# A change to a kernel

A Trainium2 kernel in Tile. Each change is traced through the code before it is run; then its result is given, and at the end why.

## The inputs

From the reference program:

~~~python
D_MODEL = 2048
BATCH = 1
SEQ = 256
DEPTH = 1
DA_HEADS = 8
DA_HEAD_DIM = 64
DA_V_DIM = 2 * DA_HEAD_DIM
NSA_HEADS = 16
NSA_KV_GROUPS = 4
NSA_HEADS_PER_GROUP = NSA_HEADS // NSA_KV_GROUPS
NSA_HEAD_DIM = 64
CMP_BLOCK = 32
CMP_STRIDE = 16
CMP_HIDDEN = 256
SLC_BLOCK = 64
SLC_TOPK = 16
N_LOCAL_BLOCKS = 2
WINDOW = 512
Q_BLOCK = 128
REL_BUCKETS = 32
REL_MAX_DIST = 128
REL_HEADS = DA_HEADS + NSA_HEADS
PEER_HEADS = 8
PEER_NKEYS = 128
PEER_EXPERTS = PEER_NKEYS * PEER_NKEYS
PEER_KEY_DIM = 128
PEER_TOPK = 16
PEER_CHUNK = 128
DN_ALPHA = (2 * DEPTH) ** 0.25
DN_BETA = (8 * DEPTH) ** -0.25
LN_EPS = 1e-5
NEG = -1e30
FORCE_SCORE = 1e4
DA_QK_W = DA_HEADS * 2 * DA_HEAD_DIM
DA_V_W = DA_HEADS * DA_V_DIM
NSA_Q_W = NSA_HEADS * NSA_HEAD_DIM
NSA_KV_W = NSA_KV_GROUPS * NSA_HEAD_DIM
NSA_GATE_W = 3 * NSA_HEADS
IN_SIZES = (DA_QK_W, DA_QK_W, DA_V_W, NSA_Q_W, NSA_KV_W, NSA_KV_W, NSA_KV_W, NSA_KV_W, NSA_KV_W, NSA_KV_W, NSA_GATE_W, D_MODEL, D_MODEL)
~~~

The reference program's inputs, by name, type and shape:

~~~text
x: float32 [1, 256, 2048]
w_in: float32 [1, 2048, 9776]
da_lam_q: float32 [1, 2, 64]
da_lam_k: float32 [1, 2, 64]
da_subln_g: float32 [1, 128]
cmp_pe_k: float32 [1, 32, 64]
cmp_w1_k: float32 [1, 2048, 256]
cmp_w2_k: float32 [1, 256, 64]
cmp_pe_v: float32 [1, 32, 64]
cmp_w1_v: float32 [1, 2048, 256]
cmp_w2_v: float32 [1, 256, 64]
w_branch_da: float32 [1, 1024, 2048]
w_branch_nsa: float32 [1, 1024, 2048]
w_out: float32 [1, 2048, 2048]
ln1_g: float32 [1, 2048]
ln1_b: float32 [1, 2048]
peer_wq: float32 [1, 2048, 1024]
peer_subkey1: float32 [1, 128, 64]
peer_subkey2: float32 [1, 128, 64]
peer_u: float32 [1, 16384, 2048]
peer_v: float32 [1, 16384, 2048]
ln2_g: float32 [1, 2048]
ln2_b: float32 [1, 2048]
rel_bias: float32 [32, 24]
~~~

## The kernel

This version passes the check below. Parts that the changes do not touch are left out, as marked.

~~~python
import math
from contextlib import ExitStack
import numpy as np
import concourse.bass as bass
import concourse.tile as tile
from concourse import mybir
from concourse._compat import with_exitstack
F32 = mybir.dt.float32
F32R = mybir.dt.float32r
F16 = mybir.dt.float16
BF16 = mybir.dt.bfloat16
U32 = mybir.dt.uint32
I32 = mybir.dt.int32
AF = mybir.ActivationFunctionType
OP = mybir.AluOpType
AX = mybir.AxisListType
PSUM = bass.MemoryType.PSUM
DRAM = bass.MemoryType.DRAM
S = 256
D = 2048
KT = 16
HALF = 1024
ALPHA = 2.0 ** 0.25
EPS = 1e-5
BIG = 3.0e38
NEG = -1e30
NCB = 15
NCAND = 50
I2 = 128
GSCALE = 2.0 ** 14
GCOST = 1.05
WARM = 12
CHUNKS = (
    ("qd0", "T", 512), ("qd1", "T", 512), ("kd0", "T", 512), ("kd1", "T", 512),
    ("vd0", "N", 512), ("vd1", "N", 512), ("cc", "T", 512), ("kk", "T", 512),
    ("qn0", "T", 512), ("qn1", "T", 512), ("vm0", "N", 280), ("vm1", "N", 280),
    ("g0", "T", 512), ("g1", "T", 512), ("g2", "T", 512), ("g3", "T", 512),
    ("g4", "T", 512), ("g5", "T", 512), ("g6", "T", 512), ("g7", "T", 512),
)
CAND_SEGS = ((0, 1, 16), (1, 1, 8), (2, 1, 5), (3, 1, 4), (4, 1, 3), (5, 3, 2), (8, 8, 1))
def dap(t, offset, ap):
    return bass.AP(tensor=t.tensor, offset=t.offset + offset, ap=ap)
class Stream:
    def __init__(self, nc, pool, nraw, nsplit):
        self.nc = nc
        self.pool = pool
        self.nraw = nraw
        self.nsplit = nsplit
        self.jobs = []
        self.raw = {}
# ... lines 51 to 55 left out
        self.depth = 2
        self.share = False
    def add(self, src, width, kind="split", dest=None, into=None):
        self.jobs.append((src, width, kind, dest, into))
    def load_to(self, n):
        while self.loaded < min(n, len(self.jobs)):
            src, width, _, _, t = self.jobs[self.loaded]
            if t is None:
                t = self.pool.tile([128, HALF], F32, name="raw", bufs=self.nraw)
            self.nc.sync.dma_start(t[:, :width], src)
            self.raw[self.loaded] = t
            self.loaded += 1
    def split_upto(self, n, sub=None):
        sub = sub or self.nc.vector
        while self.split_to < min(n, len(self.jobs), self.cap or n):
            i = self.split_to
            self.load_to(i + 1)
            _, width, kind, dest, _ = self.jobs[i]
            raw = self.raw.pop(i)
            if kind == "split":
                his, los = [], []
                nb = 1 if width <= 512 else 2
                w = width // nb
                for b in range(nb):
                    hi = self.pool.tile([128, 512], F32R, name="hi", bufs=self.nsplit)
                    lo = self.pool.tile([128, 512], F32R, name="lo", bufs=self.nsplit)
                    r = raw[:, b * w:b * w + w]
                    self.nc.scalar.copy(hi[:, :w], r)
                    (self.nc.gpsimd if self.share and b else sub).tensor_tensor(lo[:, :w], r, hi[:, :w].bitcast(F32), op=OP.subtract)
                    his.append(hi[:, :w])
                    los.append(lo[:, :w])
                self.parts[i] = (his, los)
            elif kind == "dest":
                hv, lv = dest()
                self.nc.scalar.copy(hv, raw[:, :width])
                sub.tensor_tensor(lv, raw[:, :width], hv.bitcast(F32), op=OP.subtract)
                self.parts[i] = None
            else:
                self.parts[i] = (raw,)
            self.split_to += 1
    def take(self):
        i = self.pos
        self.pos += 1
        self.split_upto(i + 1)
        return self.parts.pop(i)
    def ahead(self):
        self.split_upto(self.pos + self.depth)
        self.load_ahead()
    def load_ahead(self):
        n, free = self.split_to, self.nraw
        while n < len(self.jobs) and (free or self.jobs[n][4] is not None):
            free -= self.jobs[n][4] is None
            n += 1
        self.load_to(n)
@with_exitstack
def block_kernel(ctx, tc, x, xT, w_in, rel_bias, onehot, lamq, lamk, subln_g, pe, w1, w2k, w2v, cmask,
                 wbda, wbnsa, wout, ln1_gT, ln1_bT, ln1_g, ln1_b, wq, subk, u, v, ln2_g, ln2_b, out):
    nc = tc.nc
    V, A, PE, GP = nc.vector, nc.scalar, nc.tensor, nc.gpsimd
    ctx.enter_context(tc.manual_schedule())
    const = ctx.enter_context(tc.tile_pool(name="const", bufs=1))
    stream = ctx.enter_context(tc.tile_pool(name="stream", bufs=3))
    dram = ctx.enter_context(tc.tile_pool(name="dram", bufs=1, space=DRAM))
    psctx = ExitStack()
    ps = psctx.enter_context(tc.tile_pool(name="ps", bufs=1, space=PSUM))
    W = Stream(nc, stream, 3, 6)
# ... lines 122 to 124 left out
    state = {"c": 0.0}
    def flush(every=False):
        for q in (deferred, late) if every else (deferred,):
            for f in q:
                f()
            q.clear()
    def step(fn, credit=1.0):
        part = W.take()
        flush()
        now, late[:] = list(late), []
        state["c"] = min(state["c"] + credit, 2.0)
        post = None
        while credit and slots and state["c"] > 0 and post is None:
            cost, pre, post = slots.pop(0)
            state["c"] -= cost
            if pre:
                pre()
        for f in now:
            f()
        W.ahead()
        fn(*(part or ()))
        if post:
            post()
    def drain():
        flush(True)
        while slots:
            _, pre, post = slots.pop(0)
            if pre:
                pre()
            if post:
                post()
            flush()
    def bg(cost, pre, post=None):
        slots.append((cost, pre, post))
    def bank(name, bufs):
        return ps.tile([128, 512], F32, name=name, bufs=bufs)
    def mm(o, a, b, start, stop):
        PE.matmul(o, a, b, start=start, stop=stop, skip_group_check=True)
    def mm_T(bk, his, los, mh, ml, k0, klast):
        for a, (h, l) in enumerate(zip(his, los)):
            k = k0 + a
            for cb in range(4):
                o = bk[cb // 2][:, 256 * (cb % 2):256 * (cb % 2) + 256]
                cs = slice(128 * cb, 128 * cb + 128)
                mm(o, h[:, cs], mh[:, k, :], k == 0 and cb % 2 == 0, False)
                mm(o, h[:, cs], ml[:, k, :], False, False)
                mm(o, l[:, cs], mh[:, k, :], False, k == klast)
    def mm_N(bk, his, los, sh, sl, k0, tiles, kfirst=0, klast=15):
        for a, (h, l) in enumerate(zip(his, los)):
            k = k0 + a
            for t in tiles:
                ts = slice(128 * t, 128 * t + 128)
                mm(bk[t], sh[:, k, ts], h, k == kfirst, False)
                mm(bk[t], sh[:, k, ts], l, False, False)
                mm(bk[t], sl[:, k, ts], h, False, k == klast)
    def halves(pair):
        return [[t[:, 0:512], t[:, 512:1024]] for t in pair]
    def identity(pool):
        t = pool.tile([128, 128], F32, name="ident")
        GP.memset(t, 0.0)
        GP.affine_select(out=t, in_=t, compare_op=OP.not_equal, fill=1.0, base=0,
                         pattern=[[-1, 128]], channel_multiplier=1)
        return t
    eps = const.tile([128, 1], F32, name="eps")
    V.memset(eps, EPS)
    bias_d = dram.tile([24, 383], F32, name="bias_d")
    h_d = dram.tile([128, 2, D], F32, name="h_d")
    act_d = dram.tile([I2 // 2, 128, 512], F32, name="act_d")
    pL = ExitStack()
    lp = pL.enter_context(tc.tile_pool(name="lp", bufs=1))
    ident = identity(lp)
    warm = bank("tp", 1)
    for _ in range(WARM):
        mm(warm[:, 0:128], ident, ident, True, True)
    pX = ExitStack()
    xp = pX.enter_context(tc.tile_pool(name="xp", bufs=1))
    pA = ExitStack()
    xhi = xp.tile([128, KT, S], F32R, name="xhi")
    xlo = xp.tile([128, KT, S], F32R, name="xlo")
    def x_job(k, n):
        W.add(dap(xT, k * S, [[KT * S, 128], [1, n * S]]), n * S, "dest",
              lambda: [t[:, k:k + n, :].rearrange("p a b -> p (a b)") for t in (xhi, xlo)],
              xraw[:, k * S:(k + n) * S])
        plan.append(("x", None, 0, 0, n // 4))
    xraw = lp.tile([128, KT * S], F32, name="gn")
    plan = []
    off = 0
    for name, form, width in CHUNKS:
        for j in range(8):
# ... lines 214 to 219 left out
            else:
                if name == "qd0" and j % 2 == 0:
                    x_job(2 * j, 4)
                W.add(dap(w_in, off, [[2 * width, 128], [1, 2 * width]]), 2 * width)
# ... lines 224 to 233 left out
    for n in range(4):
        for j in range(8):
            W.add(dap(wout, (n * 8 + j) * 128 * 1024, [[1024, 128], [1, 1024]]), 1024,
                  *(("dest", lambda j=j: hold[j]) if n == 3 and j < 6 else ()))
    for n in range(2):
        for j in range(8):
            W.add(dap(wq, (n * 8 + j) * 128 * 1024, [[1024, 128], [1, 1024]]), 1024,
                  *(("dest", lambda: hold["q"]) if n == 0 and j == 3 else ()))
    for i2 in range(I2):
        for j in range(2):
            W.add(dap(u, (2 * i2 + j) * 128 * 1024, [[1024, 128], [1, 1024]]), 1024)
    W.load_ahead()
    ap_ = pA.enter_context(tc.tile_pool(name="attn", bufs=1))
    early = lp.tile([128, 4096], F32, name="gd")
    relb = ap_.tile([64, 24], F32, name="relb")
# ... lines 249 to 253 left out
    def bias_mm():
        bps = bank("lg", 2)
        PE.matmul(bps[0:24, 0:383], relb, oneh, start=True, stop=True)
        deferred.append(lambda: V.tensor_copy(brow, bps[0:24, 0:383]))
# ... lines 258 to 262 left out
    def bcast(dst, src, n):
        GP.dma_start(dst, dap(src, 0, [[0, 128], [1, n]]))
    lq = early[:, 768:896]
    lk = early[:, 896:1024]
    gsub = ap_.tile([128, 128], F32, name="gsub")
# ... lines 268 to 270 left out
    cm = ap_.tile([128, 2, 2, NCB], F32, name="cm")
    GP.dma_start(cm, cmask)
    pet = ap_.tile([128, 2, 16], F32, name="pet")
    GP.dma_start(pet, pe)
    w2ks = ap_.tile([128, 2, 128], F32, name="w2ks")
    w2vs = ap_.tile([128, 2, 64], F32, name="w2vs")
# ... lines 277 to 279 left out
    nlam = ap_.tile([128, 1], F32, name="nlam")
    lsum = ap_.tile([128, 2], F32, name="lsum")
    lam_init = 0.8 - 0.6 * math.exp(0.0)
    def lam():
        V.tensor_tensor(lq, lq, lk, op=OP.mult)
        V.tensor_reduce(out=lsum, in_=lq.rearrange("p (a b) -> p a b", a=2), op=OP.add, axis=AX.X)
        A.activation(lsum, lsum, AF.Exp)
        V.tensor_tensor(nlam, lsum[:, 1:2], lsum[:, 0:1], op=OP.subtract)
        V.tensor_scalar(nlam, nlam, -lam_init, None, op0=OP.add)
    bg(1, lam)
    qdT = ap_.tile([128, 8, S], F32, name="qdT")
    kdT = ap_.tile([128, 8, S], F32, name="kdT")
    qs = [ap_.tile([128, 8, S], F32R, name=f"qs{i}") for i in range(2)]
    vd = ap_.tile([128, 2, 1024], F32, name="vd")
    khi = ap_.tile([128, 4, 2, S], F32R, name="khi")
    klo = ap_.tile([128, 4, 2, S], F32R, name="klo")
    vm = ap_.tile([128, 2, 560], F32, name="vm")
    cT = early[:, 1024:2048].rearrange("p (a s) -> p a s", a=4)
    AT = [early[:, 2048 + 1024 * i:2048 + 1024 * i + 960].rearrange("p (a g c) -> p a g c", a=16, g=4)
# ... lines 299 to 301 left out
    hidK = ap_.tile([128, 2, 4, NCB], F32, name="hidK")
    hidV = ap_.tile([128, 2, 4, 4, 32], F32, name="hidV")
    kcT = ap_.tile([128, 4, 2, 16], F32, name="kcT")
    vcb = ap_.tile([128, 4, 256], F32, name="vcb")
    on = lp.tile([128, 2, D], F32, name="r1")
# ... lines 307 to 309 left out
    gsig = ap_.tile([128, 2, 48], F32, name="gsig")
# ... lines 311 to 313 left out
    def evac_T(name, acc, *bs):
        for b in bs:
            src = acc[b].rearrange("p (a s) -> p a s", a=2)
            if name in ("qd0", "qd1"):
                k = 4 * int(name[2]) + 2 * b
# ... lines 319 to 331 left out
            elif name[0] == "g":
                nm = "gd" if name[1] < "4" else "gn"
                if nm not in gt:
                    gt[nm] = lp.tile([128, KT, S], F32, name=nm)
# ... lines 336 to 345 left out
            else:
                A.copy(cT[:, 2 * b:2 * b + 2, :], src)
        if name == "cc" and 1 in bs:
            for i, (kv, g) in enumerate([(kv, g) for kv in range(2) for g in range(4)]):
                slots.insert(i, (0.6, lambda kv=kv, g=g: build_AT(kv, g), None))
            for kv in range(2):
                slots.insert(8 + kv, (1.0, lambda kv=kv: split_AT(kv), None))
    def evac_N(name, width, acc):
        for t in range(2):
            dst = vd if name[1] == "d" else vm
            k = int(name[2]) * width
            A.copy(dst[:, t, k:k + width], acc[t][:, :width])
        if name == "vm1":
            A.activation(gsig, vm[:, :, 512:560], AF.Exp, scale=-1.0)
            V.tensor_scalar(gsig, gsig, 1.0, None, op0=OP.add)
            V.reciprocal(gsig, gsig)
    vb = []
    def split_v():
        t = ap_.tile([128, 4, 2, 512], BF16, name="vd")
        vb.extend(t[:, i, :, :] for i in range(3))
        vs = vm[:, :, 0:512]
        for i in range(3):
            A.copy(vb[i], vs)
            if i < 2:
                GP.tensor_tensor(vs, vs, vb[i], op=OP.subtract)
        w = gsig.rearrange("p t (h b) -> p t h b", b=3)[:, :, :, 1:3]
        V.tensor_scalar(w, w, 1.0 / GSCALE, None, op0=OP.mult)
    def build_AT(kv, g):
        src = cT[64 * (g % 2):64 * (g % 2) + 64, 2 * kv + g // 2, :]
        for jj in range(2):
            s = bass.AP(tensor=src.tensor, offset=src.offset + jj, ap=[list(src.ap[0]), [2, 16], [16, NCB]])
            V.tensor_tensor(AT[kv][64 * jj:64 * jj + 64, :, g, :], s,
                            pet[64 * jj:64 * jj + 64, kv, :, None].to_broadcast([64, 16, NCB]), op=OP.add)
    def split_AT(kv):
        if kv == 0:
            t = lp.tile([128, 4096], F32R, name="gn")
            views = [t[:, 960 * i:960 * i + 960].rearrange("p (a g c) -> p a g c", a=16, g=4) for i in range(4)]
            AThi.extend(views[0:2])
            ATlo.extend(views[2:4])
        A.copy(AThi[kv], AT[kv])
        GP.tensor_tensor(ATlo[kv], AT[kv], AThi[kv].bitcast(F32), op=OP.subtract)
    tbs = {}
    def load_tb(h):
        if h < 24 and h not in tbs:
            t = ap_.tile([128, S], F32, name="tb", bufs=4)
            GP.dma_start(t, dap(bias_d, h * 383, [[1, 128], [1, S]]))
            tbs[h] = t
    units = [("da", h) for h in range(8)] + [(br, h) for h in range(16) for br in ("slc", "win")]
    ust = {}
    def u_logits(un):
        kind, h = un
        st = ust.setdefault(un, {})
        if kind == "da":
# ... lines 399 to 401 left out
            for m in range(2):
                lg = bank("lg", 2)
                q = qdT[64 * m:64 * m + 64, h, :]
                k = kdT[64 * m:64 * m + 64, h, :]
                mm(lg[:, 0:256], q[:, 128:256], k, True, True)
                mm(lg[:, 256:384], q[:, 0:128], k[:, 0:128], True, True)
                st["lg"].append((lg[:, 0:256], lg[:, 256:384]))
        elif kind == "slc":
# ... lines 410 to 414 left out
            for i, kt in enumerate((khi, klo)):
                mm(late_, q[:, 128:256], kt[:, g, :, :], i == 0, i == 1)
            for i, kt in enumerate((khi, klo)):
                mm(early_[:, 0:256], q[:, 0:128], kt[:, g, :, 0:128], i == 0, i == 1)
            for i, br in enumerate(("slc", "win")):
                ust.setdefault((br, h), {})["lg"] = [(late_[:, 256 * i:256 * i + 256],
                                                      early_[:, 128 * i:128 * i + 128])]
    def u_softmax(un):
# ... lines 423 to 427 left out
        nm = ap_.tile([128, 4], F32, name="nm", bufs=3)
        sm = ap_.tile([128, 4], F32, name="sm", bufs=6)
        st["P"] = []
        for m, lg in enumerate(st["lg"]):
            P = ap_.tile([128, 384], F32, name="P", bufs=4)
# ... lines 433 to 439 left out
        rs = ap_.tile([128, 4], F32, name="rs", bufs=6)
        V.reciprocal(rs[:, 0:2 * n], sm[:, 0:2 * n])
        if kind == "da":
            c = ap_.tile([128, 2], F32, name="cda", bufs=3)
# ... lines 444 to 457 left out
    def u_trans(un):
        st = ust[un]
        tp = bank("tp", 1)
        P = st["P"][0]
        for b in range(3):
            PE.transpose(tp[:, 128 * b:128 * b + 128], P[:, 128 * b:128 * b + 128], ident)
        st["tp"] = tp
    def u_evac(un):
        st = ust[un]
        wt = ap_.tile([128, 384], F32, name="wt", bufs=3)
# ... lines 468 to 478 left out
    def u_pv(un):
# ... lines 480 to 484 left out
        else:
            n, c0 = 64, (0 if kind == "slc" else 256) + (h // 4) * 64
            hi, lo = st["wt"]
            terms = [(hi, vb[0]), (hi, vb[1]), (hi, vb[2]), (lo, vb[0]), (lo, vb[1])]
        pv = st["pv"] = bank("pv", 1)
        cs = slice(c0, c0 + n)
        blocks = [(pv[:, n:2 * n], slice(128 * kb, 128 * kb + 128), kb, kb == 0, kb == 1) for kb in range(2)]
        for o, ws, kb, first, last in blocks + [(pv[:, 0:n], slice(256, 384), 0, True, True)]:
            for i, (w, vv) in enumerate(terms):
                mm(o, w[:, ws], vv[:, kb, cs], first and i == 0, last and i == len(terms) - 1)
    def u_out(un):
        kind, h = un
        st = ust.pop(un)
        rs, pv = st["rs"], st["pv"]
        for t in range(2):
            r = rs[:, 1 - t:2 - t]
            if kind == "da":
                V.tensor_scalar(o_sb[:, t, h * 128:h * 128 + 128], pv[:, t * 128:t * 128 + 128], r, None, op0=OP.mult)
            else:
                d = n_sb[:, t, h * 64:h * 64 + 64]
                V.scalar_tensor_tensor(d, pv[:, t * 64:t * 64 + 64], r, d, op0=OP.mult, op1=OP.add)
# ... lines 506 to 508 left out
            def pre(k=k):
                if 0 <= k - 1 < n:
                    u_softmax(us[k - 1])
                if 0 <= k - 3 < n:
                    u_evac(us[k - 3])
                if 0 <= k - 5 < n:
                    u_out(us[k - 5])
            def post(k=k):
                if 0 <= k < n:
                    u_logits(us[k])
                if 0 <= k - 2 < n:
                    u_trans(us[k - 2])
                if 0 <= k - 4 < n:
                    u_pv(us[k - 4])
# ... lines 523 to 527 left out
    def da_finish():
        st = {}
        def squares(t):
            if t == 0:
                st["sq"] = ap_.tile([128, 2, 1024], F32, name="vd")
                st["ss"] = ap_.tile([128, 2, 8], F32, name="ss")
            sq = st["sq"][:, t, :]
            V.tensor_tensor(sq, o_sb[:, t, :], o_sb[:, t, :], op=OP.mult)
            V.tensor_reduce(out=st["ss"][:, t, :], in_=sq.rearrange("p (h e) -> p h e", h=8), op=OP.add, axis=AX.X)
        def rms():
            ss = st["ss"]
            A.activation(ss, ss, AF.Sqrt, scale=1.0 / 128.0, bias=eps)
            V.reciprocal(ss, ss)
            V.tensor_scalar(ss, ss, 1.0 - lam_init, None, op0=OP.mult)
        def scale(t):
            ov = o_sb[:, t, :].rearrange("p (h e) -> p h e", h=8)
            V.tensor_tensor(ov, ov, st["ss"][:, t, :, None].to_broadcast([128, 8, 128]), op=OP.mult)
            V.tensor_tensor(ov, ov, gsub[:, None, :].to_broadcast([128, 8, 128]), op=OP.mult)
# ... lines 546 to 549 left out
        bg(2, lambda: scale(1))
    def to_T(src, hi, lo):
        def part(b):
            tp = bank("tp", 1)
            for a in range(2):
                for t in range(2):
                    PE.transpose(tp[:, 256 * a + 128 * t:256 * a + 128 * t + 128],
                                 src[:, t, (2 * b + a) * 128:(2 * b + a) * 128 + 128], ident)
            def ev():
                tv = tp.rearrange("p (a s) -> p a s", a=2)
                A.copy(hi[:, 2 * b:2 * b + 2, :], tv)
                V.tensor_tensor(lo[:, 2 * b:2 * b + 2, :], tv, hi[:, 2 * b:2 * b + 2, :].bitcast(F32),
                                op=OP.subtract)
            deferred.append(ev)
# ... lines 564 to 578 left out
    def w1_evac():
        hid = early[0:60, 1024:1536].rearrange("p (k n) -> p k n", k=2)
        for kv in range(2):
            A.copy(hid[:, kv, :], hps[kv][0:60, 0:256])
        slots.insert(0, (1, None, lambda: w1_trans(hid)))
    def w1_trans(hid):
# ... lines 585 to 589 left out
        def ev():
            A.activation(hidK, tp[:, 0:120].rearrange("p (b g c) -> p b g c", b=2, g=4), AF.Gelu_apprx_tanh)
            hv = ap_.tile([128, 2, 60], F32, name="hv")
            A.activation(hv, tp[:, 120:240].rearrange("p (b n) -> p b n", b=2), AF.Gelu_apprx_tanh)
            for b in range(2):
                V.tensor_copy(hidV[:, b, :, :, 0:NCB],
                              hv[:, b, :].rearrange("p (g c) -> p g c", g=4)[:, :, None, :]
                              .to_broadcast([128, 4, 4, NCB]))
# ... lines 598 to 605 left out
        def ev():
            for o in range(2):
                here = slice(64 * o, 64 * o + 64)
                V.tensor_copy(kcT[here, :, o, 0:NCB], p[here, 0:60].rearrange("p (g c) -> p g c", g=4))
            for r in range(4):
                V.tensor_copy(vcb[32 * r:32 * r + 32, :, 64 * r:64 * r + 64],
                              p[32 * r:32 * r + 32, 64:320].rearrange("p (g d) -> p g d", g=4))
        deferred.append(ev)
    cst = {}
    def cmp_logits():
        lg = bank("lg", 2)
        for t in range(2):
            for hp in range(8):
                mm(lg[:, t * 256 + hp * 32:t * 256 + hp * 32 + 32],
                   qnT[:, hp // 4, hp % 4, t * 128:t * 128 + 128], kcT[:, hp // 2, :, :], True, True)
        cst["lg"] = lg.rearrange("p (t h c) -> p t h c", t=2, h=16)
    def cmp_softmax():
        Pc = ap_.tile([128, 2, 16, 32], F32, name="hidV")
        GP.memset(Pc, 0.0)
        mx = ap_.tile([128, 2, 16], F32, name="cmx")
# ... lines 626 to 635 left out
    def cmp_weights():
        Pc, mx = cst["P"], cst["r"]
        for t in range(2):
            p1 = Pc[:, t, :, 0:NCB]
            V.tensor_tensor(p1, p1, cm[:, t, 1, None, :].to_broadcast([128, 16, NCB]), op=OP.mult)
            V.tensor_reduce(out=mx[:, t, :], in_=p1, op=OP.add, axis=AX.X)
        V.tensor_scalar(mx, mx, 1e-30, None, op0=OP.max)
        V.reciprocal(mx, mx)
        for t in range(2):
            V.tensor_tensor(mx[:, t, :], mx[:, t, :],
                            gsig[:, t, :].rearrange("p (h b) -> p h b", b=3)[:, :, 0], op=OP.mult)
    def cmp_trans(t):
        tp = bank("tp", 1)
        for b in range(4):
            PE.transpose(tp[:, 128 * b:128 * b + 128],
                         cst["P"][:, t, 4 * b:4 * b + 4, :].rearrange("p a b -> p (a b)"), ident)
        def ev():
            cw = ap_.tile([128, 512], F32, name="cw")
            A.copy(cw, tp)
            cst["w"] = cw
        deferred.append(ev)
    def cmp_pv(t, b):
        pv = bank("pv", 1)
        for a in range(2):
            g = 2 * b + a
            mm(pv[:, 256 * a:256 * a + 256], cst["w"][:, 128 * g:128 * g + 128], vcb[:, g, :], True, True)
        def ev():
            V.tensor_tensor(n_sb[:, t, 512 * b:512 * b + 512].rearrange("p (h d) -> p h d", h=8),
                            pv.rearrange("p (h d) -> p h d", h=8),
                            cst["r"][:, t, 8 * b:8 * b + 8, None].to_broadcast([128, 8, 64]), op=OP.mult)
        deferred.append(ev)
    parts = {}
    def parts_of(nm, tags):
        parts[nm] = [ap_.tile([128, 8, S], F32R, name=tag) for tag in tags]
    acc = {}
    for name, form, width, j, half in plan:
        if name == "x":
            step(lambda: None, half)
            continue
        if name == "w1":
            step(lambda hi, lo, kv=width, jj=j: w1_step(kv, jj, hi, lo), 0)
            continue
        if name == "cc" and j == 1:
            pipeline(units[:8], 2.6)
            da_finish()
            bg(1, lambda: parts_of("a", ("qdT", "kdT")))
            for b in range(4):
                bg(1, None, lambda b=b: to_T(o_sb, *parts["a"])(b))
        if name == "g0" and j == 0:
            bg(1, None, cmp_kv)
            bg(1, None, cmp_logits)
# ... lines 687 to 698 left out
        if form == "T":
            def fn(hi, lo, j=j, half=half):
                if j == 0 and half == 0:
                    acc["b"] = [bank("acc", 4) for _ in range(2)]
                mm_T(acc["b"], hi, lo, xhi, xlo, 2 * j + half, 15)
            step(fn, 0.5 if name == "qd0" and j == 0 else 1)
            if j == 7:
                def ev(name=name, b=acc["b"]):
                    evac_T(name, b, 0)
                    late.append(lambda: evac_T(name, b, 1))
                late.append(ev)
        else:
            def fn(hi, lo, j=j, width=width):
                if j == 0:
                    acc["b"] = [bank("acc", 4) for _ in range(2)]
                mm_N([b[:, :width] for b in acc["b"]], hi, lo, xhi, xlo, 2 * j, (0, 1))
            step(fn, width / 512)
            if j == 7:
                late.append(lambda name=name, width=width, b=acc["b"]: evac_N(name, width, b))
    mhi = xp.tile([128, KT, S], F32R, name="xhi")
    mlo = xp.tile([128, KT, S], F32R, name="xlo")
    def gates(nm, n, b):
        return gt[nm][:, 4 * n + 2 * b:4 * n + 2 * b + 2, :]
    def sigmoids(nm, n):
        g = gt[nm][:, 4 * n:4 * n + 4, :]
        A.activation(g, g, AF.Sigmoid)
    def merge_a(n, bk):
        sigmoids("gd", n)
        for b in range(2):
            gd = gates("gd", n, b)
            V.tensor_tensor(gd, bk[b].rearrange("p (a s) -> p a s", a=2), gd, op=OP.mult)
    def merge_b(n, bk, b):
        gd, gn = gates("gd", n, b), gates("gn", n, b)
        V.tensor_tensor(gn, bk[b].rearrange("p (a s) -> p a s", a=2), gn, op=OP.mult)
        V.tensor_tensor(gd, gd, gn, op=OP.add)
    def merge_parts(n, b):
        k = 4 * n + 2 * b
        gd = gates("gd", n, b)
        A.copy(mhi[:, k:k + 2, :], gd)
        V.tensor_tensor(mlo[:, k:k + 2, :], gd, mhi[:, k:k + 2, :].bitcast(F32), op=OP.subtract)
    def merge(n, bk):
        bg(1, lambda: [sigmoids("gn", n), merge_b(n, bk, 0)])
        bg(1, lambda: [merge_b(n, bk, 1), merge_parts(n, 0)])
        bg(1, lambda: merge_parts(n, 1))
    for n in range(4):
        for br in range(2):
            bk = [bank("acc", 4) for _ in range(2)]
            if n == 0 and br == 1:
                drain()
                W.share = False
            shi, slo = parts["a" if br == 0 else "n"]
            for j in range(4):
                def fn(hi, lo, j=j):
                    mm_T(bk, hi, lo, shi, slo, 2 * j, 7)
                step(fn)
            if br == 0:
# ... lines 755 to 759 left out
    r1 = lp.tile([128, 2, D], F32, name="r1")
    xt = lp.tile([128, 2, D], F32, name="gd")
# ... lines 762 to 765 left out
    st1 = const.tile([128, 2, 4, 6], F32, name="st")
    pH = ExitStack()
    hp = pH.enter_context(tc.tile_pool(name="hold", bufs=1))
    for j in range(2, 6):
        hold[j] = [hp.tile([128, HALF], F32R, name=f"h{x}{j}") for x in "hl"]
    hgn = lp.tile([128, 4, HALF], F32R, name="gn")
# ... lines 772 to 774 left out
    g1T = const.tile([128, KT], F32, name="g1T")
    b1T = const.tile([128, KT], F32, name="b1T")
    GP.dma_start(g1T, ln1_gT)
    GP.dma_start(b1T, ln1_bT)
    def residual(r, st, h, bk, t, n):
        d = r[:, t, n * 512:n * 512 + 512]
        V.scalar_tensor_tensor(d, h[:, t, n * 512:n * 512 + 512], ALPHA, bk, op0=OP.mult, op1=OP.add)
        V.bn_stats(out=st[:, t, n, :], in_=d)
    W.cap = W.pos + 33
    for n in range(4):
        bk = [bank("acc", 4) for _ in range(2)]
        def out_mm(j, hi, lo, ts_, bk=bk, **flags):
            mm_N(bk, hi, lo, mhi, mlo, 2 * j, ts_, **flags)
        for j in range(8):
            def fn(*parts, j=j):
                if n == 3:
                    hold[j] = parts or halves(hold[j])
                out_mm(j, *(parts or hold[j]), (0, 1) if n < 3 else (0,))
            W.depth = 2 if n < 2 or n == 2 and j < 5 else min(2 * j - 7, 5) if n == 2 else 5
            step(fn)
        if n < 3:
            deferred.append(lambda n=n, bk=bk: [residual(r1, st1, xt, bk[t], t, n) for t in range(2)])
    flush()
    def stats(st, t):
        mv = const.tile([128, 2], F32, name="mv", bufs=2)
        rstd = const.tile([128, 1], F32, name="rstd", bufs=2)
        V.bn_aggr(out=mv, in_=st[:, t, :, :].rearrange("p a b -> p (a b)"))
        A.activation(rstd, mv[:, 1:2], AF.Sqrt, bias=eps)
        V.reciprocal(rstd, rstd)
        return mv, rstd
    def norm(t):
        residual(r1, st1, xt, bk[t], t, 3)
        mv, rstd = stats(st1, t)
        for n in range(4):
            d = r1[:, t, n * 512:n * 512 + 512]
            V.tensor_scalar(d, d, mv[:, 0:1], rstd, op0=OP.subtract, op1=OP.mult)
    norm(0)
    pY = ExitStack()
    yp = pY.enter_context(tc.tile_pool(name="yp", bufs=1, side="right"))
    yhi = yp.tile([128, KT, S], F32R, name="yhi")
    ylo = yp.tile([128, KT, S], F32R, name="ylo")
    def y_trans(t):
        tps = []
        for c in range(4):
            tp = bank(*(("lg", 2) if c < 2 else ("tp", 1) if c == 2 else ("pv", 1)))
            for a in range(4):
                PE.transpose(tp[:, 128 * a:128 * a + 128], r1[:, t, (4 * c + a) * 128:(4 * c + a) * 128 + 128], ident)
            tps.append(tp)
        return tps
    def y_parts(t, tps, sub_eng):
        def sub(c, yt):
            h, l = [y[:, 4 * c:4 * c + 4, 128 * t:128 * t + 128] for y in (yhi, ylo)]
            sub_eng.tensor_tensor(l, yt, h.bitcast(F32), op=OP.subtract)
        last = None
        for c, tp in enumerate(tps):
            yt = hp.tile([128, 4, 128], F32, name="yt", bufs=2)
            for a in range(4):
# ... lines 832 to 835 left out
                else:
                    A.activation(yt[:, a, :], i, AF.Identity, scale=g1T[:, k:k + 1], bias=b1T[:, k:k + 1])
            A.copy(yhi[:, 4 * c:4 * c + 4, 128 * t:128 * t + 128], yt)
            if last:
                sub(*last)
            last = (c, yt)
        sub(*last)
    def out_1(js):
        for j in js:
            out_mm(j, *hold[j], (1,), kfirst=12, klast=11)
# ... lines 846 to 850 left out
    y_parts(0, tps, V)
    bkq = [bank("acc", 4) for _ in range(2)]
    first = [W.take() or halves(hold["q"]) for _ in range(4)]
    for j in range(4):
        mm_N(bkq, *first[j], yhi, ylo, 2 * j, (0,))
    norm(1)
    tps = y_trans(1)
    y_parts(1, tps, V)
    for j in range(4):
        mm_N(bkq, *first[j], yhi, ylo, 2 * j, (1,))
    W.ahead()
    pH.close()
    pX.close()
    pT = ExitStack()
    slotT = yp.tile([128, 4, S], F16, name="slotT")
    tk = pT.enter_context(tc.tile_pool(name="tk", bufs=1, side="right"))
    gb = lp.tile([128, 2, D], F32, name="gd")
    def rows_of(dst, src, q):
        c = slice(HALF * q, HALF * q + HALF)
        GP.dma_start(dst[:, c], dap(src, HALF * q, [[0, 128], [1, HALF]]))
# ... lines 871 to 875 left out
    iota = tk.tile([128, 64], F32, name="iota")
    GP.iota(iota, pattern=[[1, 64]], base=0, channel_multiplier=0, allow_small_or_imprecise_dtypes=True)
    sk = tk.tile([128, 256], F32, name="sk")
# ... lines 879 to 881 left out
    sc = tk.tile([128, 2, 8, 256], F32, name="sc")
    vv = tk.tile([128, 2, 8, 2, 16], F32, name="vv")
    ix = tk.tile([128, 2, 8, 2, 16], U32, name="ix")
    ixf = tk.tile([128, 2, 8, 2, 16], F32, name="ixf")
    cand = tk.tile([128, 2, 8, NCAND], F32, name="cand")
    cid = tk.tile([128, 2, 8, NCAND], F32, name="cid")
    best = tk.tile([128, 2, 8, 16], F32, name="best")
    pos = tk.tile([128, 2, 8, 16], U32, name="pos")
    posf = tk.tile([128, 2, 8, 16], F32, name="posf")
    eid = tk.tile([128, 2, 8, 16], F32, name="eid")
    eidi = tk.tile([128, 2, 8, 16], I32, name="eidi")
    sel = tk.tile([128, 3, 2, 128], F32, name="sel")
    gsum = tk.tile([128, 2, 8], F32, name="gsum")
    qrow = tk.tile([128, 2, 512], F32, name="qrow")
    qts = {}
    def h_rows():
        for t in range(2):
            for n in range(4):
                c = slice(n * 512, n * 512 + 512)
                d = r1[:, t, c]
                GP.tensor_tensor(d, d, gb[:, 0, c], op=OP.mult)
                GP.tensor_tensor(d, d, gb[:, 1, c], op=OP.add)
            GP.dma_start(h_d[:, t, :], r1[:, t, :])
    def q_rows():
        qts[0] = tk.tile([128, 4, S], F32, name="qt", bufs=2)
        for t in range(2):
            A.copy(qrow[:, t, :], bkq[t])
    def q_trans(t):
        tp = bank("tp", 1)
        for a in range(4):
            PE.transpose(tp[:, 128 * a:128 * a + 128], qrow[:, t, 128 * a:128 * a + 128], ident_k)
        deferred.append(lambda: A.copy(qts[0][:, :, 128 * t:128 * t + 128], tp.rearrange("p (a s) -> p a s", a=4)))
    def q_evac(bk):
        qts[1] = tk.tile([128, 4, S], F32, name="qt", bufs=2)
        for b in range(2):
            A.copy(qts[1][:, 2 * b:2 * b + 2, :], bk[b].rearrange("p (a s) -> p a s", a=2))
    def scores(h):
        lg = bank("lg", 2)
        for t in range(2):
            mm(lg[:, 256 * t:256 * t + 256], qts[h // 4][:, h % 4, 128 * t:128 * t + 128], sk, True, True)
        deferred.append(lambda: A.copy(sc[:, :, h, :], lg.rearrange("p (t n) -> p t n", t=2)))
    def top16(items):
        for src, o, i in items:
            V.max(out=o[:, 0:8], in_=src)
        ws = []
        for src, o, i in items:
            V.max_index(out=i[:, 0:8], in_max=o[:, 0:8], in_values=src)
            w = tk.tile([128, 128], F32, name="wk", bufs=4)[:, 0:src.shape[-1]]
            V.match_replace(out=w, in_to_replace=o[:, 0:8], in_values=src, imm_value=-BIG)
            ws.append(w)
        for (src, o, i), w in zip(items, ws):
            V.max(out=o[:, 8:16], in_=w)
        for (src, o, i), w in zip(items, ws):
            V.max_index(out=i[:, 8:16], in_max=o[:, 8:16], in_values=w)
    def key_top(h, t):
        top16([(sc[:, t, h, 128 * b:128 * b + 128], vv[:, t, h, b, :], ix[:, t, h, b, :]) for b in range(2)])
# ... lines 938 to 954 left out
    def cand_top(t, h):
        top16([(cand[:, t, k, :], best[:, t, k, :], pos[:, t, k, :]) for k in (h, h + 1)])
    eqs = {}
    def pick(t, h):
        if h == 0:
            V.tensor_copy(posf[:, t], pos[:, t])
        eq = tk.tile([128, 16, NCAND], F32, name="eq", bufs=2)
# ... lines 962 to 983 left out
    def sel_T(t):
        tp = bank("tp", 1)
        for c in range(3):
            PE.transpose(tp[:, 128 * c:128 * c + 128], sel[:, c, t, :], ident_k)
        def ev():
            ts = slice(128 * t, 128 * t + 128)
            A.copy(slotT[:, 0:2, ts], tp[:, 0:256].rearrange("p (c s) -> p c s", c=2))
            A.activation(slotT[:, 2, ts], tp[:, 256:384], AF.Copy, scale=GSCALE)
            V.scalar_tensor_tensor(slotT[:, 3, ts], tp[:, 256:384], GSCALE, slotT[:, 2, ts],
                                   op0=OP.mult, op1=OP.subtract)
        deferred.append(ev)
    gs = {"done": False}
    pG = [ExitStack() for _ in range(3)]
    ctx.enter_context(pG[0])
    HI = I2 // 2
    NP = I2 // 2
    def open_G(i):
        if i == 0:
            h_rows()
            pL.close()
        else:
            pT.close()
            gs["oh"] = pO.enter_context(tc.tile_pool(name="ohp", bufs=1, side="right"))
            gs["n0"] = len(stashed)
            keys = gs["keys"] = gs["oh"].tile([128, 128], F16, name="keys")
            GP.iota(keys, pattern=[[1, 128]], base=0, channel_multiplier=0, allow_small_or_imprecise_dtypes=True)
        gp = pG[i].enter_context(tc.tile_pool(name=f"gp{i}", bufs=1))
        gs["G", i] = gp.tile([128, HI, S], F32, name=f"G{i}")
    bg(0.5, lambda: open_G(0))
    for c in range(2):
        if c == 0:
            for j in range(4, 8):
                step(lambda hi, lo, j=j: mm_N(bkq, hi, lo, yhi, ylo, 2 * j, (0, 1)))
            deferred.append(q_rows)
            for t in range(2):
                bg(0.5, None, lambda t=t: q_trans(t))
        else:
            bk = [bank("acc", 4) for _ in range(2)]
            for j in range(8):
                step(lambda hi, lo, j=j: mm_T(bk, hi, lo, yhi, ylo, 2 * j, 15))
            deferred.append(lambda bk=bk: q_evac(bk))
        for h in range(4 * c, 4 * c + 4):
# ... lines 1026 to 1037 left out
    def G_pair(p):
        q = p % (NP // 2)
        return gs["G", p // (NP // 2)][:, 2 * q:2 * q + 2, :].rearrange("p a s -> p (a s)")
    def g_onehot(q):
        oa = gs["oh"].tile([128, 4, 128], F16, name="oa", bufs=2)
        eq = gs["oh"].tile([128, 4, 128], F16, name="eq", bufs=1)
        ob = gs["oh"].tile([128, 2, 4, 128], F16, name="ob", bufs=2)
        key1, key2, ghi, glo = [slotT[:, c, 4 * q:4 * q + 4, None].to_broadcast([128, 4, 128]) for c in range(4)]
        keys = gs["keys"][:, None, :].to_broadcast([128, 4, 128])
        V.tensor_tensor(eq, keys, key2, op=OP.is_equal)
        GP.tensor_tensor(ob[:, 0], eq, ghi, op=OP.mult)
        GP.tensor_tensor(ob[:, 1], eq, glo, op=OP.mult)
        V.tensor_tensor(oa, keys, key1, op=OP.is_equal)
        gs[q] = (oa, ob)
    def g_mm(q):
        gps = bank("lg", 2)
        oa, ob = gs.pop(q)
        for k in range(4):
            for c in range(2):
                mm(gps[:, 128 * k:128 * k + 128], oa[:, k, :], ob[:, c, k, :], k == 0 and c == 0, c == 1)
        def ev():
            gv = gps.rearrange("p (t i) -> p i t", t=4)
            ts = slice(4 * q, 4 * q + 4)
            n0 = min(2 * gs["n0"], HI)
            g0, g1 = gs["G", 0], gs["G", 1]
            V.scalar_tensor_tensor(g0[:, 0:n0, ts], gv[:, 0:n0, :], 1.0 / GSCALE, g0[:, 0:n0, ts],
                                   op0=OP.mult, op1=OP.mult)
            if n0 < HI:
                A.activation(g0[:, n0:HI, ts], gv[:, n0:HI, :], AF.Copy, scale=1.0 / GSCALE)
            A.activation(g1[:, :, ts], gv[:, HI:I2, :], AF.Copy, scale=1.0 / GSCALE)
            if q == 63:
                gs["done"] = True
                pO.close()
# ... lines 1071 to 1073 left out
        bg(GCOST, lambda q=q: g_onehot(q) if q < 64 else None, lambda q=q: g_mm(q - 1) if q else None)
    stashed, spilled = [], []
    for p in range(NP):
        bk = bank("acc", 4)
        for b in range(2):
            for j in range(2):
                def fn(hi, lo, b=b, j=j):
                    o = bk[:, 256 * b:256 * b + 256]
                    for a in range(8):
                        k = 8 * j + a
                        h, l = [x[a // 4][:, 128 * (a % 4):128 * (a % 4) + 128] for x in (hi, lo)]
                        mm(o, h, yhi[:, k, :], k == 0 and b == 0, False)
                        mm(o, h, ylo[:, k, :], False, False)
                        mm(o, l, yhi[:, k, :], False, k == 15)
                step(fn)
        def ev(p=p, bk=bk):
            if ("G", 1) not in gs and p < NP // 2:
                A.activation(G_pair(p), bk, AF.Gelu_apprx_tanh)
                stashed.append(p)
                return
            act = yp.tile([128, 512], F32, name="act", bufs=1)
            A.activation(act, bk, AF.Gelu_apprx_tanh)
            if gs["done"]:
                V.tensor_tensor(G_pair(p), act, G_pair(p), op=OP.mult)
            else:
                A.dma_start(act_d[p], act)
                spilled.append(p)
# ... lines 1101 to 1111 left out
    w0 = pG[2].enter_context(tc.tile_pool(name="w0", bufs=1))
    back = {}
    wsp = {}
    def reload(n):
        if n < NP and vorder[n] in spilled:
            t = wp.tile([128, 512], F32, name="back", bufs=3)
            GP.dma_start(t, act_d[vorder[n]])
            back[n] = t
    def wsplit(n):
        if n >= NP:
            return
        g = G_pair(vorder[n])
        if n in back:
            V.tensor_tensor(g, back.pop(n), g, op=OP.mult)
        pool, bufs = (wp, 3) if n else (w0, 1)
        whi = pool.tile([128, 512], F32R, name="whi", bufs=bufs)
        wlo = pool.tile([128, 512], F32R, name="wlo", bufs=bufs)
        A.copy(whi, g)
        V.tensor_tensor(wlo, g, whi.bitcast(F32), op=OP.subtract)
        wsp[n] = (whi, wlo)
    wsplit(0)
    W.split_upto(W.pos + 2)
    flush()
    psctx.close()
    pY.close()
    vps = ctx.enter_context(tc.tile_pool(name="vps", bufs=1, space=PSUM, reuse_waits="tile"))
    wp = ctx.enter_context(tc.tile_pool(name="wp", bufs=1, side="right"))
    acc = [[vps.tile([128, 512], F32, name=f"o{t}{c}") for c in range(4)] for t in range(2)]
    second_half = [n for n in range(NP) if vorder[n] >= NP // 2]
    st2 = const.tile([128, 2, 4, 6], F32, name="st")
    fin = {}
    def open_tail():
        pG[1].close()
        fp = ctx.enter_context(tc.tile_pool(name="fp", bufs=1))
        fin["h"] = fp.tile([128, 2, D], F32, name="hb")
        fin["g"] = fp.tile([128, 2, D], F32, name="g2")
# ... lines 1148 to 1152 left out
            for q in range(2):
                pieces.append(lambda i=i, src=src, q=q: rows_of(fin["g"][:, i, :], src, q))
        for n, b in held[:3]:
            for j in range(2):
                last_hold[n, b, j] = [fp.tile([128, HALF], F32R, name=f"v{x}{n}{b}{j}") for x in "hl"]
    pieces = []
    def v_mm(n, b, j, hi, lo, ts_, cs=(0, 1)):
        whi, wlo = wsp[n]
        first = n == 0 and b == 0
        last = n == NP - 1 and b == 1
        for t in ts_:
            ws = slice(256 * b + 128 * t, 256 * b + 128 * t + 128)
            for w, m, f, l in ((whi, hi, first, False), (whi, lo, False, False), (wlo, hi, False, last)):
                for c in cs:
                    mm(acc[t][2 * j + c], w[:, ws], m[c], f, l)
    for n in range(3):
        reload(n)
    for n in range(NP):
        if n == max(second_half) + 1:
            open_tail()
        reload(n + 3)
        if n < NP - 2:
            bg(0, lambda n=n: wsplit(n + 1))
        for b in range(2):
            for j in range(2):
                if n == NP - 3 and (b, j) == (0, 1):
                    bg(0, lambda: wsplit(NP - 1))
                if pieces and j == 1:
                    pieces.pop(0)()
                def fn(*parts):
                    if (n, b) in held:
                        parts = last_hold[n, b, j] = parts or halves(last_hold[n, b, j])
                    v_mm(n, b, j, *parts, (0,) if (n, b) in held else (0, 1))
# ... lines 1186 to 1189 left out
        if n == NP - 12:
            A.activation(const.tile([128, 1], F32, name="rstd", bufs=2), eps, AF.Sqrt)
# ... lines 1192 to 1195 left out
    def chunk(t, n):
        return h2[:, t, n * 512:n * 512 + 512], slice(n * 512, n * 512 + 512)
    def store(t, n):
        d, c = chunk(t, n)
        nc.sync.dma_start(out[t, :, c], d)
    def by_pool(t, n, mv, rstd):
        if n == 0:
            nmr = fin["n", t] = const.tile([128, 1], F32, name="nmr", bufs=2)
            V.scalar_tensor_tensor(nmr, mv[:, 0:1], -1.0, rstd, op0=OP.mult, op1=OP.mult)
        d, c = chunk(t, n)
        A.activation(d, d, AF.Identity, scale=rstd, bias=fin["n", t])
        GP.tensor_tensor(d, d, g2[:, 0, c], op=OP.mult)
        GP.tensor_tensor(d, d, g2[:, 1, c], op=OP.add)
        store(t, n)
    def by_dve(t, n, mv, rstd):
        d, c = chunk(t, n)
        V.scalar_tensor_tensor(d, d, mv[:, 0:1], g2[:, 0, c], op0=OP.subtract, op1=OP.mult)
        V.scalar_tensor_tensor(d, d, rstd, g2[:, 1, c], op0=OP.mult, op1=OP.add)
        store(t, n)
    for n in range(4):
        residual(h2, st2, h2, acc[0][n], 0, n)
    s0 = stats(st2, 0)
    for n in range(3):
        by_pool(0, n, *s0)
    for n in range(2):
        residual(h2, st2, h2, acc[1][n], 1, n)
    by_dve(0, 3, *s0)
    for n in range(2, 4):
        residual(h2, st2, h2, acc[1][n], 1, n)
    s1 = stats(st2, 1)
    by_pool(1, 0, *s1)
    for n in range(1, 4):
        by_dve(1, n, *s1)
_SHAPE = (1, 256, 2048)
def _tiles(w, width):
    w = np.asarray(w)
    K, N = w.shape
    return w.reshape(K // 256, 2, 128, N // width, width).transpose(3, 0, 2, 1, 4).reshape(-1)
def _buckets():
    n = np.maximum(255 - np.arange(383), 0)
    nf = np.maximum(n, 1).astype(np.float32)
    large = 16 + (np.log(nf / np.float32(16)) / np.float32(math.log(8)) * np.float32(16)).astype(np.int32)
    b = np.where(n < 16, n, np.minimum(large, 31))
    e = np.zeros((64, 383), np.float32)
    valid = 255 - np.arange(383) >= 0
    e[b[valid], np.arange(383)[valid]] = 1.0
    e[32, ~valid] = 1.0
    return e
def _cmask():
    q = np.arange(256).reshape(2, 128)
    ok = (np.arange(NCB)[None, None, :] * 16 + 31) <= q[:, :, None]
    m = np.stack([np.where(ok, 0.0, NEG), ok.astype(np.float64)], axis=2)
    return np.ascontiguousarray(m.transpose(1, 0, 2, 3)).astype(np.float32)
def _layout(i):
    i = {k: np.asarray(a) for k, a in i.items()}
    w = i["w_in"][0]
    o = np.cumsum([0, 1024, 1024, 1024, 1024, 256, 256, 256, 256, 256, 256, 48, 2048, 2048])
    c = [w[:, o[k]:o[k + 1]] for k in range(13)]
    qd, kd, vd, qn, kc, vc, ks, vs, kw, vw, gbr, gda, gnsa = c
    cat = lambda *a: np.concatenate(a, axis=1)
    w_in = np.concatenate([
        _tiles(cat(qd, kd, vd, kc, vc, ks, kw, qn), 512),
        _tiles(cat(vs, vw, gbr), 280),
        _tiles(cat(gda, gnsa), 512)])
    x = i["x"][0]
    w1 = np.stack([i["cmp_w1_k"][0], i["cmp_w1_v"][0]])
    pe = np.stack([i["cmp_pe_k"][0], i["cmp_pe_v"][0]])
    return {
        "x": x.reshape(2, 128, D),
        "xT": x.T.reshape(KT, 128, S).transpose(1, 0, 2),
        "w_in": w_in,
        "rel_bias": i["rel_bias"],
        "onehot": _buckets()[:, ::-1],
        "lamq": i["da_lam_q"].reshape(128),
        "lamk": i["da_lam_k"].reshape(128),
        "subln_g": i["da_subln_g"].reshape(128),
        "pe": pe.reshape(2, 16, 2, 64).transpose(2, 3, 0, 1).reshape(128, 2, 16),
        "w1": w1.reshape(2, 4, 4, 128, 256).transpose(0, 1, 3, 2, 4).reshape(-1),
        "w2k": i["cmp_w2_k"][0].reshape(2, 128, 64).transpose(1, 0, 2),
        "w2v": i["cmp_w2_v"][0].reshape(2, 128, 64).transpose(1, 0, 2),
        "cmask": _cmask(),
        "wbda": _tiles(i["w_branch_da"][0], 512),
        "wbnsa": _tiles(i["w_branch_nsa"][0], 512),
        "wout": _tiles(i["w_out"][0], 512),
        "ln1_gT": i["ln1_g"].reshape(KT, 128).T,
        "ln1_bT": i["ln1_b"].reshape(KT, 128).T,
        "ln1_g": i["ln1_g"].reshape(D),
        "ln1_b": i["ln1_b"].reshape(D),
        "wq": _tiles(i["peer_wq"][0], 512),
        "subk": np.stack([i["peer_subkey1"][0].T, i["peer_subkey2"][0].T]),
        "u": i["peer_u"][0].reshape(128, 128, 2, 8, 128).transpose(1, 2, 4, 3, 0).reshape(-1),
        "v": i["peer_v"][0].reshape(128, 128, 2, HALF).transpose(1, 2, 0, 3).reshape(-1),
        "ln2_g": i["ln2_g"].reshape(D),
        "ln2_b": i["ln2_b"].reshape(D),
    }
_ARGS = ["x", "xT", "w_in", "rel_bias", "onehot", "lamq", "lamk", "subln_g", "pe", "w1", "w2k", "w2v", "cmask",
         "wbda", "wbnsa", "wout", "ln1_gT", "ln1_bT", "ln1_g", "ln1_b", "wq", "subk", "u", "v", "ln2_g", "ln2_b"]
def kernel(**inputs):
    import concourse.bacc as bacc
    from concourse.bass_utils import run_bass_kernel_spmd
    nc = bacc.Bacc("TRN2", target_bir_lowering=False, num_devices=1)
    laid = _layout(inputs)
    arrays, args = {}, []
    for name in _ARGS:
        a = np.ascontiguousarray(laid[name])
        arrays[f"in_{name}_dram"] = a
        args.append(nc.dram_tensor(f"in_{name}_dram", a.shape, mybir.dt.from_np(a.dtype), kind="ExternalInput").ap())
    args.append(nc.dram_tensor("out_0_dram", (2, 128, D), F32, kind="ExternalOutput").ap())
    with tile.TileContext(nc) as tc:
        block_kernel(tc, *args)
    r = run_bass_kernel_spmd(nc, [arrays], core_ids=[0])
    return np.asarray(r.results[0]["out_0_dram"]).reshape(_SHAPE)
~~~

## The check

Each version is built for the chip and then run in the instruction-level simulator with its race detector on. The run must end, and the outputs must be finite and agree with the reference within bounds. A version can fail by a data race, a semaphore race, a deadlock, NaN or inf, wrong values, a read of memory that it has not written, or a refusal by the build. The simulator fills memory that was never written with NaN and refuses most reads of bytes that still belong to an earlier tile. Tile gives a tile its slot at its first write; tiles of one tag take their slots in the order in which the code first writes them, while other ready work may be reordered; a deadlock over slots is found when the kernel is built. The race detector takes semaphore waits and drains, with what follows from them, as order. Queue order serves between TensorE's matmuls and transposes, except in the row-tile case below; on another engine it does not order a compute instruction's write after an earlier compute instruction's read, whatever the distance. It also counts as data races, when nothing orders them, two engines on one PSUM bank and 32-partition quadrant, reads included; two matmuls from different row tiles of one tiling mode into one bank and quadrant; and two Pool instructions in which different Q7 cores both read or both write the same 16 partitions, the cores being counted from each operand's start partition. A wait on an engine's compute instruction covers its earlier compute instructions. Most reads of SBUF or PSUM bytes last written under another tensor's name are refused, padding included.

## Change 1, to the kernel above

~~~diff
--- before.py
+++ after.py
@@ -30,6 +30,8 @@
 GSCALE = 2.0 ** 14
 GCOST = 1.05
 WARM = 12
+STAG = 8
+NSTAG = 16
 CHUNKS = (
     ("qd0", "T", 512), ("qd1", "T", 512), ("kd0", "T", 512), ("kd1", "T", 512),
     ("vd0", "N", 512), ("vd1", "N", 512), ("cc", "T", 512), ("kk", "T", 512),
@@ -77,8 +79,9 @@
                 nb = 1 if width <= 512 else 2
                 w = width // nb
                 for b in range(nb):
-                    hi = self.pool.tile([128, 512], F32R, name="hi", bufs=self.nsplit)
-                    lo = self.pool.tile([128, 512], F32R, name="lo", bufs=self.nsplit)
+                    o = 8 * (i % 3)
+                    hi, lo = [self.pool.tile([128, 528], F32R, name=x, bufs=self.nsplit)[:, o:o + 512]
+                              for x in ("hi", "lo")]
                     r = raw[:, b * w:b * w + w]
                     self.nc.scalar.copy(hi[:, :w], r)
                     (self.nc.gpsimd if self.share and b else sub).tensor_tensor(lo[:, :w], r, hi[:, :w].bitcast(F32), op=OP.subtract)
@@ -1083,8 +1086,8 @@
                         k = 8 * j + a
                         h, l = [x[a // 4][:, 128 * (a % 4):128 * (a % 4) + 128] for x in (hi, lo)]
                         mm(o, h, yhi[:, k, :], k == 0 and b == 0, False)
-                        mm(o, h, ylo[:, k, :], False, False)
-                        mm(o, l, yhi[:, k, :], False, k == 15)
+                        for w, y in ((l, yhi), (h, ylo)) if p // 8 % 2 else ((h, ylo), (l, yhi)):
+                            mm(o, w, y[:, k, :], False, k == 15 and (w is l) == (p // 8 % 2 == 0))
                 step(fn)
         def ev(p=p, bk=bk):
             if ("G", 1) not in gs and p < NP // 2:
@@ -1124,8 +1127,8 @@
         if n in back:
             V.tensor_tensor(g, back.pop(n), g, op=OP.mult)
         pool, bufs = (wp, 3) if n else (w0, 1)
-        whi = pool.tile([128, 512], F32R, name="whi", bufs=bufs)
-        wlo = pool.tile([128, 512], F32R, name="wlo", bufs=bufs)
+        o = STAG * (3 * n % NSTAG)
+        whi, wlo = [pool.tile([128, 512 + STAG * NSTAG], F32R, name=x, bufs=bufs)[:, o:o + 512] for x in ("whi", "wlo")]
         A.copy(whi, g)
         V.tensor_tensor(wlo, g, whi.bitcast(F32), op=OP.subtract)
         wsp[n] = (whi, wlo)
@@ -1162,9 +1165,10 @@
         last = n == NP - 1 and b == 1
         for t in ts_:
             ws = slice(256 * b + 128 * t, 256 * b + 128 * t + 128)
-            for w, m, f, l in ((whi, hi, first, False), (whi, lo, False, False), (wlo, hi, False, last)):
-                for c in cs:
-                    mm(acc[t][2 * j + c], w[:, ws], m[c], f, l)
+            passes = ((whi, hi, first, False), (whi, lo, False, False), (wlo, hi, False, last))
+            order = [(k, c) for c in cs for k in passes] if n // 8 % 2 else [(k, c) for k in passes for c in cs]
+            for (w, m, f, l), c in order:
+                mm(acc[t][2 * j + c], w[:, ws], m[c], f, l)
     for n in range(3):
         reload(n)
     for n in range(NP):
@@ -1293,7 +1297,7 @@
 def kernel(**inputs):
     import concourse.bacc as bacc
     from concourse.bass_utils import run_bass_kernel_spmd
-    nc = bacc.Bacc("TRN2", target_bir_lowering=False, num_devices=1)
+    nc = bacc.Bacc("TRN2", target_bir_lowering=False, num_devices=1, dynamic_dma_scratch_size=8192)
     laid = _layout(inputs)
     arrays, args = {}, []
     for name in _ARGS:
~~~

### Trace

**Step 1. Hunks in order.**
- Constants: `STAG = 8`, `NSTAG = 16`.
- `split_upto`: tags `hi` and `lo` of the `stream` pool grow from 512 to 528 columns. The working view starts at `o = 8 * (i % 3)`.
- u product: for odd `p // 8` the second and third passes swap. The stop flag is recomputed. Banks are those of `acc`.
- `wsplit`: tags `whi` and `wlo`, in `w0` for n = 0 and `wp` for others, grow from 512 to 640 columns. The view starts at `STAG * (3 * n % NSTAG)`.
- `v_mm`: for odd `n // 8` the column-half loop moves outside the pass loop. Banks are `acc[t][2 * j + c]`.
- `kernel`: `Bacc` gets `dynamic_dma_scratch_size=8192`.

**Step 2. Bounds of the stream views.** Index i = 0 gives o = 0, i = 1 gives o = 8, i = 2 gives o = 16, i = 3 gives 0 again. The largest end is 16 + 512 = 528, the tile width. A 1024-wide job has nb = 2 and w = 512, so `hi[:, :w]` is the whole view. A 560-wide job has w = 280, so each view is cut to 280 columns. In bytes the start is 0, 32 or 64, a multiple of 4, which meets the element alignment that the Trainium skill's SBUF page asks for. Bounds hold.

**Step 3. Are any unwritten bytes read in those tiles?** The writers are `scalar.copy(hi[:, :w], r)` and the subtract into `lo[:, :w]`. The readers get `hi[:, :w]` and `lo[:, :w]`, appended to `his` and `los`. In `mm_T` the columns run to 128·3 + 128 = 512 for w = 512. In the u product, `x[a // 4][:, 128 * (a % 4):...]` ends at 512 of the view. `mm_N` takes `h` whole, which is w columns. The 16 spare columns are touched by nobody. Suppose a slot's earlier tenant used o = 0 and the next uses o = 16: columns 0 to 15 keep old bytes, yet no reader names them. Closed by the `append(hi[:, :w])` lines.

**Step 4. Slot turnover with shifted views.** Could a write at offset 16 hit bytes of an earlier tenant that TensorE still reads? Six slots per tag hold three 1024-wide jobs. Job i + 3's first `hi` takes the slot of job i's first `hi`, and the tile's first write waits for release of the earlier tile, which depends on all of its accessors. That is per tile, not per column range, so the shift does not open a gap. Jobs of kind `dest` break the correspondence between i % 3 and slot, but correctness never used it.

**Step 5. Views of a temporary tile.** The tile object is no longer bound to a name; only its slice survives. Is that form sound here? `top16` already writes `tk.tile([128, 128], F32, name="wk", bufs=4)[:, 0:src.shape[-1]]`, and then writes and reads that slice. The comprehension's `x` is local to the comprehension, so the argument `x` of `block_kernel` is untouched. Tags come from `name=x`, hence `hi`/`lo` and `whi`/`wlo` stay separate. The `.bitcast(F32)` falls on a slice, as `hi[:, :w].bitcast(F32)` does.

**Step 6. Bounds of the w views.** 3n % 16: n = 0 gives 0, n = 1 gives 3 (o = 24), n = 5 gives 15 (o = 120), n = 6 gives 2 (o = 16), n = 63 gives 189 % 16 = 13 (o = 104). The maximum is 120 + 512 = 632, below 640. `A.copy(whi, g)` writes all 512 columns of the view from `G_pair`, also 512 wide. `v_mm` reads `w[:, ws]` with ws ending at 256 + 128 + 128 = 512. All read columns are written under the same tile.

**Step 7. Stop and start flags in the u product.** `h` and `l` are bound once per a, and the tuples hold those same objects, so `w is l` is an exact test. For p = 0, p // 8 % 2 = 0: order (h, ylo), (l, yhi); at k = 15 stop is (w is l) == True, so the last pass stops. For p = 8 the value is 1: order (l, yhi), (h, ylo); stop is (w is l) == False, true for h, again last. For p = 63, 63 // 8 = 7, odd, the same. The first pass `mm(o, h, yhi...)` is unchanged, with start at k = 0 and b = 0 only. For b = 1 the columns 256 to 511 find their bits cleared and overwrite on that same first pass. The same three products are summed.

**Step 8. Closure on p.** `fn` does not bind `p` as a default. `step(fn)` calls `fn(*(part or ()))` inside the same iteration, so p is current. The deferred `ev` binds `p=p`. No late-binding error. The name `w` assigned in `fn` is local to it.

**Step 9. Flags in v_mm.** n = 0 gives the old order: for k = whi·hi, c = 0 and 1 start their own banks. n = 8 gives c = 0 with three passes, then c = 1 with three passes; no start flag. n = 63 is odd-grouped: for each c the last of three carries `last` when b = 1. Every c is a separate `vps` bank, so interleaving of groups cannot clear another's bits. If hidden tail calls pass a single-element `cs`, both orders collapse to the same three matmuls. `m[c]` indexes the two-element list as before. Only rounding order across other contributions changes, and none of it changes; per bank the pass order is identical.

**Step 10. Row tiles and TensorE.** All operands of the changed products span 128 partitions, so there is one row tile among them. Queue order on TensorE serves for writes into one bank.

**Step 11. Effect on selection.** The top-k chain ends before the u loop, and its products `mm_N` and `mm_T` are unaltered. The u swap alters the rounding of `bk` by fp32 ulps, which go through Gelu; no discrete choice follows.

**Step 12. Space.** Growth per partition: stream 12 tiles × 64 B = 768 B; `wp` 6 × 512 B = 3072 B; `w0` 2 × 512 B = 1024 B. Together this is 4864 B. The scratch falls from 16384 B to 8192 B, giving back 8192 B. Growth is below the return at every stage, so placement is no tighter than in the passing version, with 3328 B to spare even if all coexist.

**Step 13. Is the smaller scratch enough?** The carveout holds SWDGE descriptors of 16 B. The hang page names too many descriptors for the carveout as a cause. Among the visible Pool DMAs: `rows_of` is 128 rows of 4 KiB; `load_tb` is 128 rows of 1 KiB; `act_d` reload is 128 rows of 2 KiB; `h_d` store is 128 rows of 8 KiB. All have a contiguous last dimension, so each spreads to about 8 pairs plus one completion per engine, somewhat more if long rows are cut. 8192 B per partition holds 512 descriptors, far more. Transposed inputs such as `ln1_gT` pass through `np.ascontiguousarray`, so they are not element-strided. Some Pool DMAs sit in left-out lines and are not judged. How the builder handles ring wrap at 8192 B, the Trainium skill does not say.

**Step 14. Weighing.** No suspicion led to a fault. The riskiest new access is the shifted `whi` view at o = 120, ending at 632. It is closed by the tile width `512 + STAG * NSTAG` = 640 and by `A.copy(whi, g)` writing the entire view. The residual risk is the halved scratch. The forecast is that the version passes.

Verdict before the run: it passes the check (chance of passing: 90 in 100).

### Result

The version passed the check. It also gave the right result on a Trainium2 chip.

## Why change 1 passed

A near version was refused by the build:

~~~text
ValueError: Not enough space for pool "attn" with 89.96875 kb per partition, max_allocated=0 in MemoryType.SB. There was 87.8125 kb per partition left
  Pool allocated at kernel.py:249
  line 1309, in kernel: block_kernel(tc, *args)
~~~

From that version to this one:

~~~diff
--- before.py
+++ after.py
@@ -32,5 +32,5 @@
 WARM = 12
 STAG = 8
-NSTAG = 8
+NSTAG = 16
 CHUNKS = (
     ("qd0", "T", 512), ("qd1", "T", 512), ("kd0", "T", 512), ("kd1", "T", 512),
@@ -80,6 +80,6 @@
                 w = width // nb
                 for b in range(nb):
-                    o = STAG * (5 * i % NSTAG)
-                    hi, lo = [self.pool.tile([128, 512 + STAG * NSTAG], F32R, name=x, bufs=self.nsplit)[:, o:o + 512]
+                    o = 8 * (i % 3)
+                    hi, lo = [self.pool.tile([128, 528], F32R, name=x, bufs=self.nsplit)[:, o:o + 512]
                               for x in ("hi", "lo")]
                     r = raw[:, b * w:b * w + w]
@@ -1298,5 +1298,5 @@
     import concourse.bacc as bacc
     from concourse.bass_utils import run_bass_kernel_spmd
-    nc = bacc.Bacc("TRN2", target_bir_lowering=False, num_devices=1)
+    nc = bacc.Bacc("TRN2", target_bir_lowering=False, num_devices=1, dynamic_dma_scratch_size=8192)
     laid = _layout(inputs)
     arrays, args = {}, []
~~~

The version holds because each widened tile still covers its shifted view and still fits. The rule that decides the case comes from the message: a pool must fit in what is left per partition.

The near version gave `hi` and `lo` `512 + STAG * NSTAG` = 576 columns, which is 256 B more on each of 12 buffers, or 3072 B. The message asks 89.96875 kb for "attn" with 87.8125 kb left, so it was 2208 B short. The unwidened kernel therefore had 864 B to spare there.

This version's `[128, 528]` adds 64 B on each of 12 buffers, or 768 B, and fits. The narrowing alone gives back 2304 B and clears the shortfall by 96 B. The smaller `dynamic_dma_scratch_size=8192` then likely frees 8192 B more, since the skill's SBUF page puts the descriptor scratch at 16 KiB per partition. Neither edit was run alone.

The views stay inside: `o = 8 * (i % 3)` ends at 528 of 528, and `o = STAG * (3 * n % NSTAG)` ends at 632 of 640. The reordered passes keep the same start matmul first and the stop last in each accumulation.

The trace in hindsight. The forecast was right. Step 12 decided it: growth of 768 + 3072 + 1024 = 4864 B against 8192 B returned leaves 3328 B. Its sum does not separate out the attn stage, where the near message shows 864 B of room before any scratch cut, enough for the 768 B of this version. Step 11's opening sentence is false: the selection work is queued with `bg` and runs on into the u loop, which is why `ev` stashes early pairs while `("G", 1) not in gs` and `open_G(1)` reads `len(stashed)`. Its conclusion stands, because no printed selection step reads the u product's `bk`, and the products that feed the selection are unaltered. Step 13 rested partly on left-out Pool DMAs and on unknown ring handling; the pass and the chip run settle that the halved scratch suffices for this kernel. Steps 7 and 9 close the flag changes correctly, and the chip result agrees. Step 9 supposes single-element `cs` calls in left-out lines.

To carry over. When a change pads tiles in a long-lived pool, multiply the added bytes by every buffer of every tag and compare with the room left at each later pool, counting any scratch reduction separately.
